# A change to a kernel

A Trainium2 kernel in Tile. Each change is traced through the code before it is run; then its result is given, and at the end why.

## The inputs

From the reference program:

~~~python
D_MODEL = 1024
BATCH = 1
SEQ = 512
DEPTH = 1
HEAD_DIM = 64
N_HEADS_SB = 8
N_HEADS_MB = 8
D_SB = N_HEADS_SB * HEAD_DIM
D_MB = N_HEADS_MB * HEAD_DIM
D_MIX = D_SB + D_MB
D_PLE = 256
SB_QBLOCK = 128
MOBA_BLOCK = 256
MOBA_TOPK = 3
MOBA_QCHUNK = 16
RMS_EPS = 1e-6
kernel_name = "hybrid_stickbreak_moba_layer"
_first_inputs = setup_inputs
_narrow_inputs = setup_inputs
_drawn_inputs = setup_inputs
def setup_inputs(seed: int = 0) -> dict:
    key = jax.random.key(seed)
    ks = jax.random.split(key, 11)
    f32 = jnp.float32
    x = jax.random.normal(ks[0], (BATCH, SEQ, D_MODEL), f32)
    p = jax.random.normal(ks[1], (DEPTH, BATCH, SEQ, D_PLE), f32)
    w_in = jax.random.normal(ks[2], (DEPTH, D_MODEL, 4 * D_MIX), f32) * D_MODEL ** -0.5
    g_mix = 1.0 + 0.02 * jax.random.normal(ks[3], (DEPTH, D_MODEL), f32)
    g_out_sb = 1.0 + 0.02 * jax.random.normal(ks[4], (DEPTH, D_SB), f32)
    g_out_mb = 1.0 + 0.02 * jax.random.normal(ks[5], (DEPTH, D_MB), f32)
    w_out = jax.random.normal(ks[6], (DEPTH, D_MIX, D_MODEL), f32) * D_MIX ** -0.5
    w_ple = jax.random.normal(ks[7], (DEPTH, D_PLE, D_MODEL), f32) * D_PLE ** -0.5
    g_ple = 1.0 + 0.02 * jax.random.normal(ks[8], (DEPTH, D_MODEL), f32)
    w_ple_gate = jax.random.normal(ks[9], (DEPTH, D_MODEL, D_MODEL), f32) * D_MODEL ** -0.5
    g_final = 1.0 + 0.02 * jax.random.normal(ks[10], (D_MODEL,), f32)
    return {"x": x, "p": p, "w_in": w_in, "g_mix": g_mix, "g_out_sb": g_out_sb,
            "g_out_mb": g_out_mb, "w_out": w_out, "w_ple": w_ple, "g_ple": g_ple,
            "w_ple_gate": w_ple_gate, "g_final": g_final}
def setup_inputs(seed=0):
    import zlib
    import numpy as np
    out = dict(_first_inputs(seed))
    spreads = {}
    factors = {'g_mix': 3.78, 'g_out_sb': 8.0, 'g_out_mb': 8.0, 'g_ple': 8.0, 'g_final': 2.927}
    for name, (base, spread) in spreads.items():
        noise = np.random.default_rng([zlib.crc32(name.encode()), seed]).standard_normal(out[name].shape)
        drawn = base * np.exp(spread * noise) if base else spread * noise
        out[name] = jnp.asarray(drawn.astype(out[name].dtype))
    for name, factor in factors.items():
        out[name] = (out[name] * factor).astype(out[name].dtype)
    return out
def setup_inputs(seed=0):
    out = dict(_narrow_inputs(seed))
    wider = {'g_out_sb': 4.62, 'g_out_mb': 4.48, 'g_ple': 12.0, 'g_final': 3.29}
    for name, times in wider.items():
        mean = out[name].mean()
        out[name] = (mean + times * (out[name] - mean)).astype(out[name].dtype)
    return out
def setup_inputs(seed=0):
    import zlib
    import numpy as np
    out = dict(_drawn_inputs(seed))
    spreads = {}
    factors = {}
    for name, (base, spread) in spreads.items():
        noise = np.random.default_rng([zlib.crc32(name.encode()), seed]).standard_normal(out[name].shape)
        drawn = base * np.exp(spread * noise) if base else spread * noise
        out[name] = jnp.asarray(drawn.astype(out[name].dtype))
    for name, factor in factors.items():
        out[name] = (out[name] * factor).astype(out[name].dtype)
    return out
~~~

## The kernel

This version passes the check below. Lines that stand in the diff are not repeated here, as marked.

~~~python
from contextlib import ExitStack
import concourse.bass as bass
import concourse.tile as tile
from concourse import mybir
from concourse.masks import make_identity
from concourse._compat import with_exitstack
F32 = mybir.dt.float32
F32R = mybir.dt.float32r
BF16 = mybir.dt.bfloat16
AF = mybir.ActivationFunctionType
OP = mybir.AluOpType
P = 128
S = 512
DM = 1024
KT = DM // P
HD = 64
NH = 8
NPAIR = 8
DPLE = 256
NT = S // P
EPS = 1e-6
QKS = 0.125
NEG = -1e30
OFF = {3: 0, 2: 512, 0: 896, 1: 1024}
WID = 1280
@with_exitstack
def layer(ctx, tc, x, pT, w_qkz, w_v, gcols, g_final, w_out, w_ple, w_gate, out):
    nc = tc.nc
    cst = ctx.enter_context(tc.tile_pool(name="cst", bufs=1))
    raw = ctx.enter_context(tc.tile_pool(name="raw", bufs=3))
    wu = ctx.enter_context(tc.tile_pool(name="wu", bufs=5))
# ... lines 32 to 44 stand in the diff
    make_identity(nc, idb)
    mskb = cst.tile([P, P], BF16, name="mskb")
    nc.gpsimd.memset(mskb, 0.0)
    nc.gpsimd.affine_select(out=mskb, in_=mskb, compare_op=OP.is_gt, fill=NEG, base=0,
                            pattern=[[-1, P]], channel_multiplier=1)
    ones = cst.tile([P, 1], F32, name="ones")
# ... lines 51 to 166 stand in the diff
            src = ps.rearrange("p t r e d -> p (t r) e d")
# ... lines 168 to 204 stand in the diff
            nc.vector.tensor_tensor_reduce(out=s[:, a:b], in0=sc[:, a:b], in1=bias[:, S - (b - a):], scale=1.0,
# ... lines 206 to 212 stand in the diff
            nc.scalar.activation(w[:, a:b], s[:, a:b], AF.Exp, scale=QKS, bias=nm[:, i:i + 1],
                                 accum_out=l[:, i:i + 1])
        rl = sm.tile([P, NT], F32, name="rl")
        nc.vector.reciprocal(rl, l)
        for i in (3, 2, 0, 1):
# ... lines 218 to 378 stand in the diff
    import concourse.tile as _tile
    from concourse import mybir as _mybir
    from concourse.bass_utils import run_bass_kernel_spmd as _run
    a = {k: _np.asarray(v) for k, v in inputs.items()}
    w_in = a["w_in"][0]
    w8 = w_in.reshape(KT, P, 8, 4, P)
    w_qkz = w8[:, :, [0, 1, 3, 4, 5, 7]].transpose(2, 3, 1, 0, 4).reshape(24, P, KT * P)
    wv = w_in.reshape(2, 4, P, 8, 2, 256)[:, :, :, [2, 6]]
    w_v = wv.transpose(3, 4, 0, 2, 1, 5).reshape(4, 2, P, 4 * 256)
    gcols = _np.concatenate([a["g_mix"][0], a["g_out_sb"][0], a["g_out_mb"][0], a["g_ple"][0]])
    arrays = {
        "x": a["x"][0], "pT": a["p"][0, 0].T.reshape(2, P, S), "w_qkz": w_qkz, "w_v": w_v,
        "gcols": gcols.reshape(3 * KT, P).T, "g_final": a["g_final"], "w_out": a["w_out"][0],
        "w_ple": a["w_ple"][0], "w_gate": a["w_ple_gate"][0],
    }
    arrays = {f"in_{k}_dram": _np.ascontiguousarray(v) for k, v in arrays.items()}
    nc = _bacc.Bacc("TRN2", target_bir_lowering=False, num_devices=1)
    args = [nc.dram_tensor(k, v.shape, _mybir.dt.from_np(v.dtype), kind="ExternalInput").ap()
            for k, v in arrays.items()]
    out = nc.dram_tensor("out_dram", (S, DM), F32, kind="ExternalOutput").ap()
    with _tile.TileContext(nc) as tc:
        layer(tc, *args, out)
    r = _run(nc, [arrays], core_ids=[0])
    return r.results[0]["out_dram"].reshape(1, S, DM)
~~~

## The check

Each version is built for the chip and then run in the instruction-level simulator with its race detector on. The run must end, and the outputs must be finite and agree with the reference within bounds. A version can fail by a data race, a semaphore race, a deadlock, NaN or inf, wrong values, a read of memory that it has not written, or a refusal by the build. The simulator fills memory that was never written with NaN and refuses most reads of bytes that still belong to an earlier tile. Tile gives a tile its slot at its first write; tiles of one tag take their slots in the order in which the code first writes them, while other ready work may be reordered; a deadlock over slots is found when the kernel is built.

## Change 1, to the kernel above

~~~diff
--- before.py
+++ after.py
@@ -32,13 +32,67 @@
     big = ctx.enter_context(tc.tile_pool(name="big", bufs=1))
     yp = ctx.enter_context(tc.tile_pool(name="yp", bufs=1))
     sm = ctx.enter_context(tc.tile_pool(name="sm", bufs=4))
+    at = ctx.enter_context(tc.tile_pool(name="at", bufs=2))
     dram = ctx.enter_context(tc.tile_pool(name="dram", bufs=1, space=bass.MemoryType.DRAM))
-    pj = ctx.enter_context(tc.tile_pool(name="pj", bufs=2, space=bass.MemoryType.PSUM))
-    att = tc.tile_pool(name="att", bufs=2)
-    ap_ = att.__enter__()
-    aps = tc.tile_pool(name="aps", bufs=1, space=bass.MemoryType.PSUM)
-    aps_ = aps.__enter__()
+    pp = ctx.enter_context(tc.tile_pool(name="pp", bufs=1, space=bass.MemoryType.PSUM))
     pl_d = dram.tile([NT, P, DM], F32, name="pl_d")
+    def bank():
+        return pp.tile([P, S], F32, name="pj", bufs=2)
+    def mm(ps, lhsT, rhs, start, stop):
+        tc.keep_in_program_order(nc.tensor.matmul(ps, lhsT=lhsT, rhs=rhs, start=start, stop=stop))
+    def tr(ps, src):
+        tc.keep_in_program_order(nc.tensor.transpose(ps, src, idf))
+    def mul3(ps, ah, al, bh, bl, start, stop):
+        mm(ps, ah, bh, start, False)
+        mm(ps, ah, bl, False, False)
+        mm(ps, al, bh, False, stop)
+    def split(hi, lo, src, scale=None):
+        if scale is None:
+            nc.scalar.copy(hi, src)
+            nc.vector.tensor_sub(lo, src, hi.bitcast(F32))
+        else:
+            nc.scalar.activation(hi, src, AF.Copy, scale=scale)
+            nc.vector.scalar_tensor_tensor(lo, src, scale, hi.bitcast(F32), op0=OP.mult, op1=OP.subtract)
+    def load(src, cut=None):
+        r = raw.tile([P, DM], F32, name="raw")
+        nc.sync.dma_start(r.rearrange("p (k c) -> p k c", k=cut) if cut else r, src)
+        return r
+    def unit(src, cut=None):
+        r = load(src, cut)
+        w = wu.tile([P, 2, DM], F32R, name="wu")
+        split(w[:, 0, :], w[:, 1, :], r)
+        return w
+    def rstd(dst, ss, n, width):
+        t = sm.tile([P, NT], F32, name="rs_t")
+        nc.vector.tensor_scalar(t[:, :width], ss, 1.0 / n, EPS, op0=OP.mult, op1=OP.add)
+        nc.gpsimd.tensor_tensor(dst, t[:, :width], mhalf[:, :width], op=OP.pow)
+    pu = wu.tile([P, 2, 2, S], F32R, name="pu", tag="wu")
+    wp = [wu.tile([P, 2, 2, S], F32R, name=f"wp{n}", tag="wu") for n in range(2)]
+    xs = [None] * NT
+    def load_half(w, k, src):
+        r = raw.tile([P, S], F32, name="rawh", tag="raw")
+        nc.sync.dma_start(r, src)
+        split(w[:, k, 0, :], w[:, k, 1, :], r)
+    def load_x(t):
+        xs[t] = at.tile([P, DM], F32, name=f"xs{t}", tag="A" if t < 2 else "C")
+        nc.sync.dma_start(xs[t], x[t * P:(t + 1) * P, :])
+    def norm_x(t):
+        junk = at.tile([P, WID + 1], F32, name="B", bufs=1)
+        ss = sm.tile([P, 1], F32, name="ss")
+        nc.scalar.activation(junk[:, :DM], xs[t], AF.Square, accum_out=ss)
+        r = sm.tile([P, 1], F32, name="r")
+        rstd(r, ss, DM, 1)
+        nc.vector.tensor_scalar_mul(xs[t], xs[t], r)
+    for k in range(2):
+        load_half(pu, k, pT[k])
+        load_half(wp[0], k, w_ple[k * P:(k + 1) * P, :S])
+    load_x(0)
+    for k in range(2):
+        load_half(wp[1], k, w_ple[k * P:(k + 1) * P, S:])
+    for t in range(1, NT):
+        load_x(t)
+    mhalf = cst.tile([P, NT], F32, name="mhalf")
+    nc.gpsimd.memset(mhalf, -0.5)
     idf = cst.tile([P, P], F32, name="idf")
     make_identity(nc, idf)
     idb = cst.tile([P, P], BF16, name="idb")
@@ -51,116 +105,61 @@
     nc.gpsimd.memset(ones, 1.0)
     zero = cst.tile([P, 1], F32, name="zero")
     nc.gpsimd.memset(zero, 0.0)
-    mhalf = cst.tile([P, NT], F32, name="mhalf")
-    nc.gpsimd.memset(mhalf, -0.5)
     gc = cst.tile([P, 3 * KT], F32, name="gc")
-    rel = ap_.tile([P, S], F32, name="rel", bufs=1)
-    def mm(ps, lhsT, rhs, start, stop):
-        tc.keep_in_program_order(nc.tensor.matmul(ps, lhsT=lhsT, rhs=rhs, start=start, stop=stop))
-    def tr(ps, src):
-        tc.keep_in_program_order(nc.tensor.transpose(ps, src, idf))
-    def mul3(ps, ah, al, bh, bl, start, stop):
-        mm(ps, ah, bh, start, False)
-        mm(ps, ah, bl, False, False)
-        mm(ps, al, bh, False, stop)
-    def split(hi, lo, src, scale=None):
-        if scale is None:
-            nc.scalar.copy(hi, src)
-            nc.vector.tensor_sub(lo, src, hi.bitcast(F32))
-        else:
-            nc.scalar.activation(hi, src, AF.Copy, scale=scale)
-            nc.vector.scalar_tensor_tensor(lo, src, scale, hi.bitcast(F32), op0=OP.mult, op1=OP.subtract)
-    def unit(src, shape, scale=None, name="wu", pool=None):
-        r = raw.tile([P, 1024], F32, name="raw")
-        nc.sync.dma_start(r.rearrange(shape[0], **shape[1]) if shape else r, src)
-        w = (pool or wu).tile([P, 2, 1024], F32R, name=name)
-        split(w[:, 0, :], w[:, 1, :], r, scale)
-        return w
-    def rstd(dst, ss, n, width):
-        t = sm.tile([P, NT], F32, name="rs_t")
-        nc.vector.tensor_scalar(t[:, :width], ss, 1.0 / n, EPS, op0=OP.mult, op1=OP.add)
-        nc.gpsimd.tensor_tensor(dst, t[:, :width], mhalf[:, :width], op=OP.pow)
-    praw = raw.tile([P, 2, S], F32, name="raw")
-    nc.sync.dma_start(praw, pT.rearrange("k p t -> p k t"))
-    pu = wu.tile([P, 2, 2, S], F32R, name="wu")
-    split(pu[:, 0], pu[:, 1], praw)
-    wp = [unit(w_ple[k * P:(k + 1) * P, :], None) for k in range(2)]
-    xs = []
-    for t in range(NT):
-        xt = ap_.tile([P, DM], F32, name="A" if t < 2 else "C")
-        nc.sync.dma_start(xt, x[t * P:(t + 1) * P, :])
-        xs.append(xt)
     nc.sync.dma_start(gc, gcols)
-    def w_unit(u):
-        return unit(w_qkz[u], None)
-    def v_units(g):
-        return [unit(w_v[g, h], None) for h in range(2)]
+    rel = at.tile([P, S], F32, name="rel", bufs=1)
     nc.gpsimd.iota(rel, pattern=[[1, S]], base=-384, channel_multiplier=-1,
                    allow_small_or_imprecise_dtypes=True)
     nc.gpsimd.affine_select(out=rel, in_=rel, compare_op=OP.is_ge, fill=NEG, base=384,
                             pattern=[[-1, S]], channel_multiplier=1)
-    xn = []
-    for t in range(NT):
-        junk = ap_.tile([P, WID + 1], F32, name="B", bufs=1)
-        ss = sm.tile([P, 1], F32, name="ss")
-        nc.scalar.activation(junk[:, :DM], xs[t], AF.Square, accum_out=ss)
-        r = sm.tile([P, 1], F32, name="r")
-        rstd(r, ss, DM, 1)
-        nc.vector.tensor_scalar_mul(xs[t], xs[t], r)
-    for t in range(NT):
-        for n in range(2):
-            ps = pj.tile([P, S], F32, name="pj")
-            for k in range(2):
-                mul3(ps, pu[:, 0, k, t * P:(t + 1) * P], pu[:, 1, k, t * P:(t + 1) * P],
-                     wp[k][:, 0, n * S:(n + 1) * S], wp[k][:, 1, n * S:(n + 1) * S], k == 0, k == 1)
-            pt = ap_.tile([P, S], F32, name="tmp")
-            nc.scalar.copy(pt, ps)
-            nc.sync.dma_start(pl_d[t, :, n * S:(n + 1) * S], pt)
+    UNIT = {"q": 0, "k": 4, "z": 8}
     hT = [big.tile([P, KT, S], F32R, name="hTh"), big.tile([P, KT, S], F32R, name="hTl")]
-    for k in range(KT):
-        ps = aps_.tile([P, S], F32, name="tp", bufs=2)
-        for t in range(NT):
-            nc.tensor.transpose(ps[:, t * P:(t + 1) * P], xs[t][:, k * P:(k + 1) * P], idf)
-        split(hT[0][:, k, :], hT[1][:, k, :], ps, gc[:, k:k + 1])
-    def proj(w):
+    Q, K, V, O, W, szg, acc, yh, yl = {}, {}, {}, {}, {}, {}, {}, {}, {}
+    units = {}
+    def fetch(item):
+        kind, a = item
+        if kind in UNIT:
+            units[item] = [unit(w_qkz[12 * (a // 4) + UNIT[kind] + a % 4])]
+        elif kind == "v":
+            units[item] = [unit(w_v[a, h]) for h in range(2)]
+        else:
+            half, n = a
+            units[item] = [unit(w_out[(4 * half + 2 * u) * P:(4 * half + 2 * u + 2) * P, n * S:(n + 1) * S].rearrange(
+                "(k p) c -> p k c", p=P), cut=2) for u in range(2)]
+    def proj_step(ps, w, k):
         wv = w.rearrange("p a (k c) -> p a k c", c=P)
-        ps = pj.tile([P, S], F32, name="pj")
-        for k in range(KT):
-            mul3(ps, wv[:, 0, k, :], wv[:, 1, k, :], hT[0][:, k, :], hT[1][:, k, :],
-                 k == 0, k == KT - 1)
-        return ps
-    def proj_q(w):
-        ps = proj(w)
-        Q = [ap_.tile([P, S], F32R, name=f"Q{e}") for e in range(2)]
+        mul3(ps, wv[:, 0, k, :], wv[:, 1, k, :], hT[0][:, k, :], hT[1][:, k, :], k == 0, k == KT - 1)
+    def end_q(ps, pr):
+        Q[pr] = [at.tile([P, S], F32R, name=f"Q{e}") for e in range(2)]
         for e in range(2):
             hi, lo = slice(e * HD, (e + 1) * HD), slice((1 - e) * HD, (2 - e) * HD)
-            nc.scalar.copy(Q[e][hi], ps[hi])
-            nc.vector.tensor_sub(Q[e][lo], ps[hi], Q[e][hi].bitcast(F32))
-        return Q
-    def proj_k(w):
-        ps = proj(w)
-        K = [ap_.tile([P, S], F32R, name=f"K{e}") for e in range(2)]
-        KL = ap_.tile([P, S], F32R, name="KL")
+            nc.scalar.copy(Q[pr][e][hi], ps[hi])
+            nc.vector.tensor_sub(Q[pr][e][lo], ps[hi], Q[pr][e][hi].bitcast(F32))
+    def end_k(ps, pr):
+        Kh = [at.tile([P, S], F32R, name=f"K{e}") for e in range(2)]
+        KL = at.tile([P, S], F32R, name="KL")
+        K[pr] = (Kh, KL)
         for e in range(2):
             hi, lo = slice(e * HD, (e + 1) * HD), slice((1 - e) * HD, (2 - e) * HD)
-            nc.scalar.copy(K[e][hi], ps[hi])
-            nc.scalar.copy(K[e][lo], ps[hi])
-            nc.vector.tensor_sub(KL[hi], ps[hi], K[e][hi].bitcast(F32))
-        return K, KL
-    szg = {}
-    def proj_z(w, pr):
-        ps = proj(w)
-        sg = ap_.tile([P, S], F32, name="tmp")
+            nc.scalar.copy(Kh[e][hi], ps[hi])
+            nc.scalar.copy(Kh[e][lo], ps[hi])
+            nc.vector.tensor_sub(KL[hi], ps[hi], Kh[e][hi].bitcast(F32))
+    def end_z(ps, pr):
+        sg = at.tile([P, S], F32, name="tmp")
         nc.scalar.activation(sg, ps, AF.Sigmoid)
         szg[pr] = yp.tile([P, S], F32, name=f"szg{pr}", tag=f"y{pr}")
         nc.vector.scalar_tensor_tensor(szg[pr], ps, gc[:, KT + pr:KT + pr + 1], sg, op0=OP.mult, op1=OP.mult)
-    def proj_v(ws):
-        v = ap_.tile([P, NT, 2, 4, HD], F32R, name="v")
+    END = {"q": end_q, "k": end_k, "z": end_z}
+    def run_v(g):
+        ws = units.pop(("v", g))
+        v = V[g] = at.tile([P, NT, 2, 4, HD], F32R, name="v")
         for h in range(2):
-            ps = pj.tile([P, 2, 2, 2, HD], F32, name="pj")
+            ps = bank().rearrange("p (t r e d) -> p t r e d", t=2, r=2, e=2)
             for tt in range(2):
                 t = 2 * h + tt
                 for k in range(KT):
+                    if k % 2 == 0:
+                        yield
                     wv = ws[k // 4].rearrange("p a (k c) -> p a k c", c=256)
                     mul3(ps[:, tt], hT[0][:, k, t * P:(t + 1) * P], hT[1][:, k, t * P:(t + 1) * P],
                          wv[:, 0, k % 4, :], wv[:, 1, k % 4, :], k == 0, k == KT - 1)
@@ -168,37 +167,136 @@
             vv = v[:, 2 * h:2 * h + 2].rearrange("p t r b d -> p (t r) b d")
             nc.scalar.copy(vv[:, :, 0::3, :], src)
             nc.vector.tensor_sub(vv[:, :, 1:3, :], src, vv[:, :, 0::3, :].bitcast(F32))
-        return v
-    def scores(e, Q, K, KL, mask):
-        sc = aps_.tile([P, 3 * S], F32, name="sc")
+    def out_step(ps, half, t, n, k, start, stop):
+        w = units[("o", (half, n))][k // 2]
+        y, ts_, cs = 4 * half + k, slice(t * P, (t + 1) * P), slice(k % 2 * S, (k % 2 + 1) * S)
+        mul3(ps, yh[y][:, ts_], yl[y][:, ts_], w[:, 0, cs], w[:, 1, cs], start, stop)
+    x2, r_o = [None], [None, None]
+    def end_out(ps, half, t, n):
+        ns = slice(n * S, (n + 1) * S)
+        nc.vector.scalar_tensor_tensor(x2[0][:, t, ns], ps, r_o[half][:, t:t + 1], x2[0][:, t, ns],
+                                       op0=OP.mult, op1=OP.add)
+    def run_out(half, n):
+        for t in range(NT):
+            ps = bank()
+            for k in range(4):
+                yield
+                out_step(ps, half, t, n, k, k == 0, k == 3)
+            end_out(ps, half, t, n)
+    def run_proj(kind, pr):
+        ps = bank()
+        w, = units.pop((kind, pr))
+        for k in range(KT):
+            yield
+            proj_step(ps, w, k)
+        END[kind](ps, pr)
+    def run(item):
+        kind, a = item
+        return run_v(a) if kind == "v" else run_out(*a) if kind == "o" else run_proj(kind, a)
+    items = [(i[0], int(i[1])) for i in
+             "v0 z0 q1 k1 z1 q2 k2 v1 q3 k3 z2 z3 z4 z5 q4 k4 z6 z7 v2 q5 k5 q6 k6 v3 q7 k7".split()]
+    items += [("o", (0, 0)), ("o", (0, 1))]
+    later = [("o", (1, 0)), ("o", (1, 1))]
+    hooks = {}
+    def stream():
+        fetch(items[0])
+        for i, it in enumerate(items):
+            for nxt in (items + later)[i + 1:i + 3]:
+                if nxt not in units:
+                    fetch(nxt)
+            if it in hooks:
+                hooks[it]()
+            yield from run(it)
+    steps = [0]
+    fs = stream()
+    def F(n):
+        for _ in range(n):
+            next(fs, None)
+            steps[0] += 1
+    def F_to(n):
+        F(max(0, n - steps[0]))
+    def ple(t, n):
+        ps = bank()
+        for k in range(2):
+            mul3(ps, pu[:, k, 0, t * P:(t + 1) * P], pu[:, k, 1, t * P:(t + 1) * P],
+                 wp[n][:, k, 0, :], wp[n][:, k, 1, :], k == 0, k == 1)
+        pt = at.tile([P, S], F32, name="tmp")
+        if n:
+            nc.scalar.copy(pt, ps)
+        else:
+            nc.vector.tensor_copy(pt, ps)
+        nc.sync.dma_start(pl_d[t, :, n * S:(n + 1) * S], pt)
+    tb = [pp.tile([P, S], F32, name="tp", bufs=2) for _ in range(2)] + [pp.tile([P, S], F32, name="av")]
+    sc3 = pp.tile([P, 3 * S], F32, name="sc")
+    tb += [sc3[:, i * S:(i + 1) * S] for i in range(3)]
+    def tr_x(t, ks):
+        for k in ks:
+            tr(tb[k][:, t * P:(t + 1) * P], xs[t][:, k * P:(k + 1) * P])
+    def end_x(k):
+        split(hT[0][:, k, :], hT[1][:, k, :], tb[k], gc[:, k:k + 1])
+    for t in range(NT):
+        ple(t, 0)
+    norm_x(0)
+    fetch(("q", 0))
+    fetch(("k", 0))
+    ple(0, 1)
+    norm_x(1)
+    ple(1, 1)
+    tr_x(0, range(6))
+    norm_x(2)
+    ple(2, 1)
+    tr_x(1, range(6))
+    ple(3, 1)
+    norm_x(3)
+    tr_x(2, range(6))
+    tr_x(3, range(6))
+    for k in range(6):
+        end_x(k)
+    next(fs)
+    pq, pk = bank(), bank()
+    wq, wk = units.pop(("q", 0))[0], units.pop(("k", 0))[0]
+    for k in range(KT):
+        proj_step(pq, wq, k)
+        proj_step(pk, wk, k)
+        if k in (1, 2):
+            tb.append(pp.tile([P, S], F32, name="tp", bufs=2))
+            for t in range(NT):
+                tr_x(t, [k + 5])
+            end_x(k + 5)
+    end_q(pq, 0)
+    end_k(pk, 0)
+    def scores(h):
+        pr, e = divmod(h, 2)
+        q_, (Kh, KL) = Q[pr][e], K[pr]
+        sc = pp.tile([P, 3 * S], F32, name="sc")
         hi = slice(e * HD, (e + 1) * HD)
         for i in (3, 2, 0, 1):
             n = P * (i + 1)
             o = sc[:, OFF[i]:OFF[i] + n]
             q = slice(i * P, (i + 1) * P)
-            nc.tensor.matmul(o, lhsT=Q[e][:, q], rhs=K[e][:, :n], start=True, stop=False)
-            nc.tensor.matmul(o, lhsT=Q[e][hi, q], rhs=KL[hi, :n], start=False, stop=not mask)
-            if mask:
-                nc.tensor.matmul(o[:, i * P:], lhsT=idb, rhs=mskb, start=False, stop=True)
+            mm(o, q_[:, q], Kh[e][:, :n], True, False)
+            mm(o, q_[hi, q], KL[hi, :n], False, h >= NH)
+            if h < NH:
+                mm(o[:, i * P:], idb, mskb, False, True)
         return sc
-    def front_sb(e, Q, K, KL):
-        sc = scores(e, Q, K, KL, True)
-        keep = ap_.tile([P, WID], F32, name="A")
+    def front_sb(h):
+        sc = scores(h)
+        keep = at.tile([P, WID], F32, name="A")
         nc.scalar.activation(keep, sc[:, :WID], AF.Sigmoid, scale=-QKS)
-        w = ap_.tile([P, WID], F32, name="C")
+        w = at.tile([P, WID], F32, name="C")
         nc.scalar.activation(w, sc[:, :WID], AF.Sigmoid, scale=QKS)
-        inc = ap_.tile([P, WID + 1], F32, name="B", bufs=1)
+        inc = at.tile([P, WID + 1], F32, name="B", bufs=1)
         for i in (3, 2, 0, 1):
             a, b = OFF[i], OFF[i] + P * (i + 1)
             nc.vector.tensor_tensor_scan(inc[:, a:b][:, ::-1], keep[:, a:b][:, ::-1],
                                          zero.to_broadcast([P, b - a]), 1.0, op0=OP.mult, op1=OP.add)
         nc.vector.tensor_mul(w[:, :WID - 1], w[:, :WID - 1], inc[:, 1:WID])
         return w
-    def front_mb(e, h, Q, K, KL):
-        bias = ap_.tile([P, S], F32, name="bias")
-        nc.vector.tensor_scalar_mul(bias, rel, 2.0 ** -(h + 1) / QKS)
-        sc = scores(e, Q, K, KL, False)
-        s = ap_.tile([P, WID], F32, name="A")
+    def front_mb(h):
+        bias = at.tile([P, S], F32, name="bias", bufs=1)
+        nc.vector.tensor_scalar_mul(bias, rel, 2.0 ** -(h - NH + 1) / QKS)
+        sc = scores(h)
+        s = at.tile([P, WID], F32, name="A")
         m = sm.tile([P, NT], F32, name="m")
         for i in (3, 2, 0, 1):
             a, b = OFF[i], OFF[i] + P * (i + 1)
@@ -206,7 +304,7 @@
                                            scalar=-3e38, op0=OP.add, op1=OP.max, accum_out=m[:, i:i + 1])
         nm = sm.tile([P, NT], F32, name="nm")
         nc.vector.tensor_scalar_mul(nm, m, -QKS)
-        w = ap_.tile([P, WID], F32, name="C")
+        w = at.tile([P, WID], F32, name="C")
         l = sm.tile([P, NT], F32, name="l")
         for i in (3, 2, 0, 1):
             a, b = OFF[i], OFF[i] + P * (i + 1)
@@ -218,161 +316,224 @@
             a, b = OFF[i], OFF[i] + P * (i + 1)
             nc.vector.tensor_scalar_mul(w[:, a:b], w[:, a:b], rl[:, i:i + 1])
         return w
-    def back(e, hh, w, v, o):
-        av = aps_.tile([P, S], F32, name="av")
-        done = 0
-        for js in ((0,), (1, 3), (2,)):
-            tp = aps_.tile([P, S], F32, name="tp", bufs=2)
-            c, at = 0, {}
-            for j in js:
-                at[j] = c
-                for i in range(j, NT):
-                    nc.tensor.transpose(tp[:, c:c + P], w[:, OFF[i] + j * P:OFF[i] + (j + 1) * P], idf)
-                    c += P
-            ph = ap_.tile([P, S], F32R, name="ph", bufs=4)
-            plo = ap_.tile([P, S], F32R, name="plo", bufs=4)
-            split(ph[:, :c], plo[:, :c], tp[:, :c])
-            for j in js:
+    def front(h):
+        W[h] = front_sb(h) if h < NH else front_mb(h)
+    JS = ((0,), (1, 3), (2,))
+    wt = {}
+    def trans(h, c):
+        w = W[h]
+        tp = pp.tile([P, S], F32, name="tp", bufs=2)
+        n, off = 0, {}
+        for j in JS[c]:
+            off[j] = n
+            for i in range(j, NT):
+                tr(tp[:, n:n + P], w[:, OFF[i] + j * P:OFF[i] + (j + 1) * P])
+                n += P
+        ph = at.tile([P, S], F32R, name="ph", bufs=3)
+        plo = at.tile([P, S], F32R, name="plo", bufs=3)
+        split(ph[:, :n], plo[:, :n], tp[:, :n])
+        wt[c] = ph, plo, off
+    def sums(h, c):
+        v, hh = V[h // 4], h % 4
+        if c == 0:
+            wt["av"] = pp.tile([P, S], F32, name="av")
+        av = wt["av"]
+        ph, plo, off = wt[c]
+        for part in (ph, plo):
+            for j in JS[c]:
                 n = S - j * P
-                for part in (ph, plo):
-                    nc.tensor.matmul(av[:, j * P:], lhsT=v[:, j, hh // 2, :, :].rearrange("p b d -> p (b d)")[
-                        :, (hh % 2) * P:(hh % 2 + 1) * P], rhs=part[:, at[j]:at[j] + n],
-                        start=done == 0, stop=done == 7)
-                    done += 1
-        a, b = slice(e * HD, (e + 1) * HD), slice((1 - e) * HD, (2 - e) * HD)
-        t = ap_.tile([P, S], F32, name="tmp")
-        nc.scalar.copy(t[a], av[b])
-        nc.vector.tensor_add(o[a], av[a], t[a])
-    acc, yh, yl = {}, {}, {}
+                mm(av[:, j * P:], v[:, j, hh // 2, :, :].rearrange("p b d -> p (b d)")[
+                    :, (hh % 2) * P:(hh % 2 + 1) * P], part[:, off[j]:off[j] + n],
+                    c == 0 and part is ph, c == 2 and part is plo)
+        if c == 2:
+            pr, e = divmod(h, 2)
+            if e == 0:
+                O[pr] = at.tile([P, S], F32, name="o")
+            o = O[pr]
+            a, b = slice(e * HD, (e + 1) * HD), slice((1 - e) * HD, (2 - e) * HD)
+            t = at.tile([P, S], F32, name="tmp")
+            nc.scalar.copy(t[a], av[b])
+            nc.vector.tensor_add(o[a], av[a], t[a])
+            if e:
+                pair_end(pr, o)
     def pair_end(pr, o):
         half = pr // 4
         if pr % 4 == 0:
             acc[half] = yp.tile([P, S], F32, name=f"acc{half}")
             nc.scalar.activation(acc[half], o, AF.Square)
         else:
-            sq = ap_.tile([P, S], F32, name="tmp")
+            sq = at.tile([P, S], F32, name="tmp")
             nc.scalar.activation(sq, o, AF.Square)
             nc.vector.tensor_add(acc[half], acc[half], sq)
         nc.vector.tensor_mul(o, o, szg[pr])
-        yh[pr] = yp.tile([P, S], F32R, name="yh", bufs=5)
+        yh[pr] = yp.tile([P, S], F32R, name="yh", bufs=7)
         yl[pr] = yp.tile([P, S], F32R, name=f"yl{pr}", tag=f"y{pr}")
         split(yh[pr], yl[pr], o)
     def row_scale(half):
-        ps = pj.tile([P, S], F32, name="pj")
+        ps = pp.tile([P, S], F32, name="av")
         for t in range(NT):
-            nc.tensor.matmul(ps[:, t:t + 1], lhsT=acc[half][:, t * P:(t + 1) * P], rhs=ones, start=True, stop=True)
-        r = yp.tile([P, NT], F32, name=f"r{half}")
-        rstd(r, ps[:, :NT], 512, NT)
-        return r
-    def out_units(half):
-        return [unit(w_out[(4 * half + k) * P:(4 * half + k + 1) * P, :], None) for k in range(4)]
-    def out_part(half, t, n, wo):
-        ps = pj.tile([P, S], F32, name="pj")
-        ts_, ns = slice(t * P, (t + 1) * P), slice(n * S, (n + 1) * S)
+            mm(ps[:, t:t + 1], acc[half][:, t * P:(t + 1) * P], ones, True, True)
+        r_o[half] = yp.tile([P, NT], F32, name=f"r{half}")
+        rstd(r_o[half], ps[:, :NT], 512, NT)
+    wg = {}
+    def gate_unit(k, hi, lo):
+        r = load(w_gate[k * P:(k + 1) * P, :])
+        g = gc[:, 2 * KT + k:2 * KT + k + 1]
+        if len(hi) == 1:
+            split(hi[0], lo[0], r, g)
+            wg[k] = [(hi[0][:, n * S:(n + 1) * S], lo[0][:, n * S:(n + 1) * S]) for n in range(2)]
+        else:
+            for n in range(2):
+                split(hi[n], lo[n], r[:, n * S:(n + 1) * S], g)
+            wg[k] = [(hi[n], lo[n]) for n in range(2)]
+    def start_out():
+        x2[0] = big.tile([P, NT, DM], F32, name="x2", tag="hTh")
+        nc.sync.dma_start(x2[0], x.rearrange("(t p) d -> p t d", p=P))
+        w = big.tile([P, 2, 2, DM], F32R, name="wg01", tag="hTl")
+        for k in range(2):
+            gate_unit(k, [w[:, k, 0, :]], [w[:, k, 1, :]])
+        w = at.tile([P, 2, DM], F32R, name="wg2", tag="v")
+        gate_unit(2, [w[:, 0, :]], [w[:, 1, :]])
+    hooks[("o", (0, 0))] = start_out
+    TARGET = [22, 42, 62, 82, 102, 122, 142, 162, 178, 194, 206, 218, 232, 246, 258, 266]
+    for h in range(2 * NH):
+        if h == 0:
+            front(0)
+        else:
+            b = h - 1
+            trans(b, 0)
+            F(1)
+            front(h)
+            F(1)
+            trans(b, 1)
+            F(2)
+            sums(b, 0)
+            trans(b, 2)
+            F(2)
+            sums(b, 1)
+            F(2)
+            sums(b, 2)
+        F_to(TARGET[h])
+        if h == NH:
+            row_scale(0)
+    held = {}
+    def hold(t, n, ps):
+        held[t, n] = ps
+        for k in range(3):
+            yield
+            out_step(ps, 1, t, n, k, k == 0, False)
+    def part():
+        sc = pp.tile([P, 3 * S], F32, name="sc")
+        yield from hold(1, 0, sc[:, :S])
+        yield from hold(1, 1, sc[:, S:2 * S])
+        yield from hold(2, 0, sc[:, 2 * S:])
+        yield from hold(0, 0, bank())
+        yield from hold(0, 1, bank())
+    ps_ = part()
+    next(ps_)
+    def G(n):
+        while n and steps[0] < 272:
+            F(1)
+            n -= 1
+        for _ in range(n):
+            next(ps_, None)
+    b = 2 * NH - 1
+    trans(b, 0)
+    G(2)
+    trans(b, 1)
+    G(2)
+    sums(b, 0)
+    trans(b, 2)
+    G(3)
+    sums(b, 1)
+    sums(b, 2)
+    G(7)
+    row_scale(1)
+    G(100)
+    for k, tags in ((3, ("wu",)), (4, ("Q0", "Q1", "K0", "K1")), (5, ("Q0", "Q1", "K0", "K1")), (6, ("KL", "KL", "y0", "y1")),
+                    (7, ("y2", "y3", "rel", "bias"))):
+        if len(tags) == 1:
+            w = wu.tile([P, 2, DM], F32R, name="wg3", tag="wu")
+            gate_unit(k, [w[:, 0, :]], [w[:, 1, :]])
+        else:
+            w = [(yp if g[0] == "y" else at).tile([P, S], F32R, name=f"wg{k}{i}", tag=g,
+                                                  **({"bufs": 1} if g in ("rel", "bias") else {}))
+                 for i, g in enumerate(tags)]
+            gate_unit(k, w[:2], w[2:])
+    gf = at.tile([P, DM], F32, name="gf", tag="B", bufs=1)
+    nc.sync.dma_start(gf, g_final.rearrange("(o d) -> o d", o=1).broadcast_to([P, DM]))
+    def finish(t, n):
+        ps = held[t, n]
+        out_step(ps, 1, t, n, 3, False, True)
+        end_out(ps, 1, t, n)
+    def whole(t, n):
+        ps = bank()
         for k in range(4):
-            mul3(ps, yh[4 * half + k][:, ts_], yl[4 * half + k][:, ts_], wo[k][:, 0, ns], wo[k][:, 1, ns],
-                 k == 0, k == 3)
-        return ps
-    def qk_units(pr):
-        b = 12 * (pr // 4) + pr % 4
-        return lambda: w_unit(b), lambda: w_unit(b + 4)
-    def z_unit(pr):
-        return w_unit(12 * (pr // 4) + 8 + pr % 4)
-    QK, V, O, W = {}, {}, {}, {}
-    def do_qk(pr):
-        uq, uk = qk_units(pr)
-        wq = uq()
-        wk = uk()
-        QK[pr] = (proj_q(wq), *proj_k(wk))
-    def do_v(g):
-        V[g] = proj_v(v_units(g))
-    def do_z(pr):
-        proj_z(z_unit(pr), pr)
-    def front(h):
-        pr, e = divmod(h, 2)
-        Q, (K, KL) = QK[pr][0], QK[pr][1:]
-        W[h] = front_sb(e, Q, K, KL) if h < NH else front_mb(e, h - NH, Q, K, KL)
-    def do_back(h):
-        pr, e = divmod(h, 2)
-        if e == 0:
-            O[pr] = ap_.tile([P, S], F32, name="o")
-        back(e, h % 4, W.pop(h), V[h // 4], O[pr])
-        if e:
-            pair_end(pr, O[pr])
-    fill = {
-        0: [(do_v, 0), (do_z, 0)], 1: [(do_qk, 1)], 2: [(do_z, 1), (do_z, 2)], 3: [(do_qk, 2)],
-        4: [(do_v, 1)], 5: [(do_qk, 3), (do_z, 3)], 6: [(do_z, 4), (do_z, 5), (do_z, 6)],
-        7: [(do_z, 7), (do_qk, 4), (do_v, 2)], 8: [], 9: [(do_qk, 5)], 10: [(do_v, 3)], 11: [(do_qk, 6)],
-        12: [], 13: [(do_qk, 7)], 14: [], 15: [],
-    }
-    do_qk(0)
-    for h in range(2 * NH):
-        front(h)
-        if h:
-            do_back(h - 1)
-        for f, a in fill[h]:
-            f(a)
-    x2 = big.tile([P, NT, DM], F32, name="hTh")
-    xr = big.tile([P, NT, DM], F32, name="hTl")
-    nc.sync.dma_start(xr, x.rearrange("(t p) d -> p t d", p=P))
-    r_sb = row_scale(0)
-    wo = out_units(0)
-    for t in range(NT):
-        for n in range(2):
-            ps = out_part(0, t, n, wo)
-            ns = slice(n * S, (n + 1) * S)
-            nc.vector.scalar_tensor_tensor(x2[:, t, ns], ps, r_sb[:, t:t + 1], xr[:, t, ns], op0=OP.mult, op1=OP.add)
-    do_back(2 * NH - 1)
-    aps.__exit__(None, None, None)
-    att.__exit__(None, None, None)
-    tl = ctx.enter_context(tc.tile_pool(name="tl", bufs=2))
-    tps = ctx.enter_context(tc.tile_pool(name="tps", bufs=2, space=bass.MemoryType.PSUM))
-    gf = tl.tile([P, DM], F32, name="gf", bufs=1)
-    nc.sync.dma_start(gf, g_final.rearrange("(o d) -> o d", o=1).broadcast_to([P, DM]))
-    wo = out_units(1)
-    tlw = ctx.enter_context(tc.tile_pool(name="tlw", bufs=7))
-    wg = [unit(w_gate[k * P:(k + 1) * P, :], None, gc[:, 2 * KT + k:2 * KT + k + 1], "wg" if k < 7 else "wu", tlw if k < 7 else wu)
-          for k in range(KT)]
-    r_mb = row_scale(1)
-    def x2_tile(t):
-        for n in range(2):
-            ps = out_part(1, t, n, wo)
-            ns = slice(n * S, (n + 1) * S)
-            nc.vector.scalar_tensor_tensor(x2[:, t, ns], ps, r_mb[:, t:t + 1], x2[:, t, ns], op0=OP.mult, op1=OP.add)
+            yield
+            out_step(ps, 1, t, n, k, k == 0, k == 3)
+        end_out(ps, 1, t, n)
+    def rest():
+        for t, n in ((1, 0), (1, 1), (2, 0)):
+            yield
+            finish(t, n)
+        for t, n in ((2, 1), (3, 0), (3, 1)):
+            yield from whole(t, n)
+    rs = rest()
+    def R(n):
+        for _ in range(n):
+            next(rs, None)
     def rms2(t):
-        junk = tl.tile([P, DM], BF16, name="junk", bufs=1)
+        junk = at.tile([P, DM], BF16, name="junk", tag="o")
         ss = sm.tile([P, 1], F32, name="ss")
-        nc.scalar.activation(junk, x2[:, t, :], AF.Square, accum_out=ss)
+        nc.scalar.activation(junk, x2[0][:, t, :], AF.Square, accum_out=ss)
         r = sm.tile([P, 1], F32, name="r2")
         rstd(r, ss, DM, 1)
         return r
-    def gate_tile(t):
+    H2 = {}
+    def h2(t, c):
+        if c == 0:
+            H2[t] = [at.tile([P, KT, P], F32R, name=f"h2{i}", tag="AC"[i]) for i in range(2)]
+        tp = pp.tile([P, 4, P], F32, name="tp2", tag="tp", bufs=2)
+        for k in range(4):
+            tr(tp[:, k, :], x2[0][:, t, (4 * c + k) * P:(4 * c + k + 1) * P])
+        split(H2[t][0][:, 4 * c:4 * c + 4, :], H2[t][1][:, 4 * c:4 * c + 4, :], tp)
+    def gate_steps(t, n, ps, ks):
+        for k in ks:
+            mul3(ps, H2[t][0][:, k, :], H2[t][1][:, k, :], wg[k][n][0], wg[k][n][1], k == 0, k == KT - 1)
+    def end_gate(t, n, ps, r, pt):
+        ns = slice(n * S, (n + 1) * S)
+        gs = at.tile([P, S], F32, name="tmp")
+        nc.scalar.activation(gs, ps, AF.Sigmoid, scale=r)
+        nc.vector.tensor_mul(gs, gs, pt)
+        nc.vector.tensor_add(x2[0][:, t, ns], x2[0][:, t, ns], gs)
+    finish(0, 0)
+    finish(0, 1)
+    next(rs)
+    R(7)
+    h2(0, 0)
+    h2(0, 1)
+    R(100)
+    gb = pp.tile([P, 3, S], F32, name="gb", tag="sc")
+    at_b = 0
+    for t in range(NT):
         r = rms2(t)
-        hh = tl.tile([P, 2, KT, P], F32R, name="h2")
-        for c in range(2):
-            tp = tps.tile([P, 4, P], F32, name="tp2")
-            for k in range(4):
-                nc.tensor.transpose(tp[:, k, :], x2[:, t, (4 * c + k) * P:(4 * c + k + 1) * P], idf)
-            split(hh[:, 0, 4 * c:4 * c + 4, :], hh[:, 1, 4 * c:4 * c + 4, :], tp)
-        pt = tl.tile([P, DM], F32, name="pl")
-        nc.sync.dma_start(pt, pl_d[t])
+        pt = [at.tile([P, S], F32, name="pl", tag="ph", bufs=3) for n in range(2)]
+        for n in range(2):
+            nc.sync.dma_start(pt[n], pl_d[t, :, n * S:(n + 1) * S])
+        for n in range(2):
+            ps = gb[:, at_b % 3, :]
+            at_b += 1
+            gate_steps(t, n, ps, range(4))
+            if t + 1 < NT:
+                h2(t + 1, n)
+            gate_steps(t, n, ps, range(4, KT))
+            end_gate(t, n, ps, r, pt[n])
+        r3 = rms2(t)
         for n in range(2):
             ns = slice(n * S, (n + 1) * S)
-            ps = tps.tile([P, S], F32, name="pg")
-            for k in range(KT):
-                mul3(ps, hh[:, 0, k, :], hh[:, 1, k, :], wg[k][:, 0, ns], wg[k][:, 1, ns], k == 0, k == KT - 1)
-            gs = tl.tile([P, S], F32, name="gs")
-            nc.scalar.activation(gs, ps, AF.Sigmoid, scale=r)
-            nc.vector.tensor_mul(gs, gs, pt[:, ns])
-            nc.vector.tensor_add(x2[:, t, ns], x2[:, t, ns], gs)
-        r3 = rms2(t)
-        ot = tl.tile([P, DM], F32, name="pl")
-        nc.vector.scalar_tensor_tensor(ot, x2[:, t, :], r3, gf, op0=OP.mult, op1=OP.mult)
-        nc.sync.dma_start(out[t * P:(t + 1) * P, :], ot)
-    for t in range(NT):
-        x2_tile(t)
-    for t in range(NT):
-        gate_tile(t)
+            ot = at.tile([P, S], F32, name="ot", tag="plo", bufs=3)
+            nc.vector.scalar_tensor_tensor(ot, x2[0][:, t, ns], r3, gf[:, ns], op0=OP.mult, op1=OP.mult)
+            nc.sync.dma_start(out[t * P:(t + 1) * P, ns], ot)
 def kernel(**inputs):
     import numpy as _np
     import concourse.bacc as _bacc
~~~

### Trace

1. Hunks in order.
 - Hunk 1: one `at` SBUF pool and one `pp` PSUM pool replace `att`, `pj`, `aps`. `pu`/`wp` move to tag `wu`, and `load_half`, `load_x`, `norm_x` are new. `mhalf` moves up.
 - Hunk 2: projections become generators (`run_v`, `run_proj`) driven by `stream`, with `fetch` filling `units`.
 - Hunk 3: `out_step`, `run_out`, `F`, `ple`, and the prologue with `tb` on banks `tp`, `av`, `sc`. `scores` and the fronts take `h`; `bias` gets bufs=1.
 - Hunk 4: the max loop's `w` moves to `at`.
 - Hunk 5: `back` becomes `trans`/`sums`, with `ph`/`plo` bufs=3 and `yh` bufs=7. Also `start_out`, the head loop with `TARGET`, `part`, gate weights on old tags, and the tail in `gb`.

2. SBUF bytes per partition.
 - `at`: A and C 20480, B 5152 padded, rel 2048, tmp 4096, Q0/Q1/K0/K1/KL 20480, v 16384, bias 2048, ph and plo 12288, o 4096, giving 87072.
 - raw 12288, wu 40960, big 32768.
 - yp: 4096 + 16384 + 14336 + 64 = 34880. sm: 8·4·32 = 1024. cst: 1216.
 - The total is 210208. The Trainium skill's SBUF page gives about 208 KiB usable, so about 2,600 bytes remain. The old attention phase sums to 93216 + 12288 + 40960 + 32768 + 30784 + 1024 + 1216 = 212256, more than this. It fits.

3. PSUM: pj 2, tp 2, av 1, sc 3, which is 8 banks. `gb` is [P,3,512] fp32, three banks in tag `sc`; `tp2` is one bank. It fits exactly.

4. Is anything read before it exists? `rstd` reads `mhalf`, whose memset precedes the first `norm_x`. `idf` precedes `tr_x`, and `gc` is loaded before `end_x`. `pu[:, k, 0/1]` and `wp[n][:, k, 0/1]` are both written by `load_half` for k = 0, 1 before `ple`. `tb[6]` and `tb[7]` are appended at k=1 and k=2, transposed and split before `proj_step` reaches k=6 and 7. Nothing is left unwritten.

5. Does the prologue deadlock on `wu`? First writes run pu, wp0, wp1, q0, k0 (five slots), then v0a, v0b, z0, q1. v0a, v0b and z0 can take the pu/wp slots after `ple(3,1)`; q1 waits for q0 or k0. Its copy stands earlier in code than the last `end_x`, but those splits use other tags and are not pinned by `keep_in_program_order`, so here the unready copy does not hold them back. q0's matmuls need no later unit, so no cycle forms. v0's `bank()` is called before `pq, pk` but first written after them, so it takes its slot after them.

6. Step counts. One `next(fs)` reaches the first yield, so F number n does piece n. Cumulative ends: v0 16, z0 24, q1 32, k1 40, z1 48, k2 64, v1 80, k3 96, z2 104, z3 112, z4 120, z5 128, k4 144, z6 152, z7 160, v2 176, k5 192, k6 208, v3 224, q7 232, k7 240, o00 256, o01 272.
 - h=1: starts at 22, `sums(0,0)` at 26, V[0] complete at 16.
 - h=2: starts at 42, `front(2)` needs k1 at 40.
 - h=8: starts at 162, needs k4 at 144; pair 3 needs z3.
 - h=9: starts at 178, V[2] complete at 176.
 - h=10: starts at 194, k5 at 192.
 - h=12: starts at 218, k6 at 208. h=13: starts at 232, V[3] at 224.
 - h=14: starts at 246, k7 at 240.
 Every producer is ahead of its consumer in code.

7. Can PE program order meet slot reuse in a cycle? The third Q0 is written at step 56, in h=2, after `front(1)`'s scores. Pair 6's, at 200 in h=10, needs pair 4, heads 8 and 9, already scored. Pair 7's at 232 needs pair 5, heads 10 and 11. v2's first write near 168 needs V[0], last read by head 3; v3's near 216 needs V[1], last read by head 7. Each release stands before the waiting write.

8. `start_out` runs when F 240 ends, in h=13. `x2` and `wg01` take hTh and hTl after their last projection. `wg2` takes V[2]'s slot; heads 8 to 11 ended in h=12. `x2` receives x by DMA before the first `end_out`, and `r_o[0]` was set at h=8.

9. `yh` with 7 slots: the eighth write, yh[7], needs yh[0] free. From 266, `G(2)`, `G(2)` and `G(3)` bring steps to 272 before `sums(15,2)` calls `pair_end(7)`. All half-0 reads precede it in PE order, which leaves no cycle.

10. The `wu` end phase: o10b waits for o00's release and o11b for o01's. `hold(1,1)` reads o11b at k=2, after F 272. Then four o1 units and `wg3` fill five slots.

11. Accumulation groups. `part` holds (1,0), (1,1), (2,0) in three separate `sc` banks and (0,0), (0,1) in the two `pj` banks, k=0 to 2. `finish` adds k=3 with stop. Would a start flag clear another open group? The Trainium skill's PSUM page says the first matmul clears bits over the whole 2 KiB bank; each open group has its own bank, and `row_scale(1)` uses `av`. In `sums`, start is given once, on j=0, which covers all 512 columns; pieces 1 and 2 add. `run_v` finishes tt=0 before tt=1 starts, and only bits are cleared.

12. `ph` slots: three per head; the next head's first waits on `sums(b,0)`, earlier in code. In tag C, W[b] and W[h] are the two live tiles.

13. Reused tags for the gate: k=4 and 5 take both buffers of Q0, Q1, K0, K1 after head 15's scores. k=6 takes both KL plus y0, y1 (yl[0], yl[1], last read by half 0). k=7 takes y2, y3, rel, bias after the last bias multiply. wg hi/lo layouts match `gate_steps`: `w[:2]` hi, `w[2:]` lo, indexed by n.

14. Tail values: `R(7)` finishes (1,0), (1,1), (2,0) and (2,1), and `R(100)` the rest. `h2(t+1, n)` reads x2 of t+1, complete by then and not yet changed by `end_gate(t+1)`. H2 has two buffers. `gb` rotates over three banks; a later start waits for the sigmoid read on the same tile. The out unit's `cs = k % 2 * S` matches the `(k p)` load. The ALiBi factor `h - NH + 1` equals the old one.

15. Operands: GpSimd touches only SBUF; `rstd` moves PSUM through VectorE first. F32R operands come from F32R-writing splits, and transposes are fp32 with fp32 `idf`.

16. No fault was found. The riskiest access is yh[7] taking yh[0]'s slot, closed by `G` reaching 272 before `sums(b, 2)`; next is the SBUF total, about 2,600 bytes under the limit and below the old one. The forecast is a pass, with residual doubt on slot scheduling.

Verdict before the run: it passes the check (chance of passing: 87 in 100).

### Result

The version passed the check.

## Why change 1 passed

A near version deadlocked:

~~~text
DeadlockException: Deadlock detected!
Tile bias_2757 (needed by I-2758, InstTensorScalarPtr from kernel.py::297) is waiting for a slot of tag 'bias' (without tag= or offset=, a tile's tag is its name) of pool 'at' (bufs=1); all of that tag's slots are held by bias_2629.
Tile av_2567 (needed by I-2568, InstMatmult from kernel.py::42) is waiting for a slot of tag 'av' (without tag= or offset=, a tile's tag is its name) of pool 'pp' (bufs=1); all of that tag's slots are held by av_2520.
[cut]
~~~

From that version to this one:

~~~diff
--- before.py
+++ after.py
@@ -390,5 +390,4 @@
         x2[0] = big.tile([P, NT, DM], F32, name="x2", tag="hTh")
         nc.sync.dma_start(x2[0], x.rearrange("(t p) d -> p t d", p=P))
-        row_scale(0)
         w = big.tile([P, 2, 2, DM], F32R, name="wg01", tag="hTl")
         for k in range(2):
@@ -416,4 +415,6 @@
             sums(b, 2)
         F_to(TARGET[h])
+        if h == NH:
+            row_scale(0)
     held = {}
     def hold(t, n, ps):
~~~

The easiest place to break was the single `av` slot (`bufs=1`). `sums` takes it at `c == 0` and finishes with it only in `sums(b, 2)`, with `F` calls in between. The near version called `row_scale(0)` inside `start_out`.

That hook runs at the end of `F` step 240. In the trip h=13 the count starts at 232 and stands at 238 after `trans(b, 2)` and its `F(2)`. `sums(b, 1)` follows, and the next `F(2)` reaches 240 before `sums(b, 2)`. `row_scale(0)` then first wrote a new `av` while head 12's was open. That head's last matmuls stood later in the order that `mm` fixes with `keep_in_program_order`, so neither could go first. The message shows this: av_2567, needed by an InstMatmult, waits while av_2520 holds the slot. The `bias` wait is likely downstream: later scores sit behind the blocked matmul.

Here `if h == NH: row_scale(0)` runs after `sums(b, 2)` and `F_to(TARGET[h])`. Head 7's `av` is finished, `acc[0]` is complete, and head 8's `av` is first written in the next trip. The deciding rule comes from the code and the stated slot rule.

On a chip. No chip run of this version is shown, and a pass in the simulator leaves that open.

The trace in hindsight. The forecast was right, but no step tested the line that decides this case. Step 8 had both facts, `start_out` in h=13 and `r_o[0]` set at h=8, without asking who holds `av` at either point. Step 11 named `av` only for `row_scale(1)`.

Step 1 is false in "Hunk 2: projections become generators (`run_v`, `run_proj`) driven by `stream`": `run_proj` and `stream` stand in hunk 3. Its "`pu`/`wp` move to tag `wu`" is also false: in the old code both were already named `wu`, so they had that tag before. Its "the max loop's `w`" is wrong too: the `w` in hunk 4 is made after the max loop and is written by the `AF.Exp` loop.

The recounts hold: 210208 and 212256 bytes, 8 banks, the step ends, and 266 + 2 + 2 + 3 passing 272. The pass settles the doubts on `wu` order, `yh` with 7 slots and the SBUF total for build and simulator. Step 16 ranked `yh` riskiest; the near run points to `av`.

To carry over. When work is interleaved through a generator with hooks, count the step at which each hook fires and check that no single-buffer PSUM tag it writes is held open by a group whose remaining matmuls come later in a fixed TensorE order.
